# A change to a kernel

A Trainium2 kernel in Tile. Each change is traced through the code before it is run; then its result is given, and at the end why.

## The inputs

From the reference program:

~~~python
D_MODEL = 1024
BATCH = 1
SEQ = 256
DEPTH = 1
CHUNK = 64
GMLP_BLOCK = 128
GMLP_GROUPS = 4
GMLP_WIDTH = D_MODEL
GMLP_GROUP_DIM = GMLP_WIDTH // GMLP_GROUPS
SB_HEADS = 16
SB_HEAD_DIM = 64
SB_WIDTH = SB_HEADS * SB_HEAD_DIM
SB_QBLOCK = 128
D_FF = 2816
N_BRANCHES = 2
D_IN = 2 * GMLP_WIDTH + 3 * SB_WIDTH + N_BRANCHES * D_MODEL
EPS = 1e-6
DEPTH_2 = 2
N_HEADS = 16
HEAD_DIM = D_MODEL // N_HEADS
D_FF_2 = 4 * D_MODEL
N_A_LAYERS = DEPTH_2 // 2
N_B_LAYERS = DEPTH_2 - N_A_LAYERS
MOBA_BLOCK = 256
MOBA_TOPK = 3
MOBA_Q_CHUNK = 16
FOX_Q_BLOCK = 128
RMS_EPS = 1e-6
NEG_INF = -1e30
_drawn_inputs = setup_inputs
def setup_inputs(seed=0):
    out = dict(first_inputs(seed))
    for name, value in second_inputs(seed + 1).items():
        if name != "x":
            out[name + "_2"] = value
    return out
def setup_inputs(seed=0):
    import zlib
    import numpy as np
    out = dict(_drawn_inputs(seed))
    spreads = {}
    factors = {'b_gate': 5.164,
     'gmlp_ln_g': 4.17,
     'gmlp_ln_b': 3.738,
     'ff2_norm': 2.975,
     'attn_norm_2': 8.0,
     'kv_norm_2': 8.0,
     'mlp_norm_2': 3.553,
     'final_norm_2': 2.854}
    for name, (base, spread) in spreads.items():
        noise = np.random.default_rng([zlib.crc32(name.encode()), seed]).standard_normal(out[name].shape)
        drawn = base * np.exp(spread * noise) if base else spread * noise
        out[name] = __import__('jax').numpy.asarray(drawn.astype(out[name].dtype))
    for name, factor in factors.items():
        out[name] = (out[name] * factor).astype(out[name].dtype)
    return out
~~~

## The kernel

This version passes the check below. Parts that the changes do not touch are left out, as marked.

~~~python
from contextlib import ExitStack
import concourse.bass as bass
import concourse.tile as tile
from concourse import mybir
from concourse._compat import with_exitstack
F32 = mybir.dt.float32
F32R = mybir.dt.float32r
BF = mybir.dt.bfloat16
I32 = mybir.dt.int32
AF = mybir.ActivationFunctionType
OP = mybir.AluOpType
AX = mybir.AxisListType
D = 1024
T = 256
DFF = 2816
DFF2 = 4096
EPS = 1e-6
NEG = -1e30
RAW = 6
# ... lines 20 to 30 stand in the diff
def decoder_kernel(
    ctx: ExitStack,
    tc: tile.TileContext,
    x, ff1_norm, ff1_w_gate, ff1_w_up, ff1_w_down, mix_norm, w_in, b_gate, gmlp_ln_g, gmlp_ln_b,
    gmlp_w_s, gmlp_b_s, w_branch_a, w_branch_b, w_out, ff2_norm, ff2_w_gate, ff2_w_up,
    ff2_w_down, final_norm, attn_norm_2, moba_w_qkv_2, fox_w_q_2, w_o_2, kv_norm_2, w_kv_2,
    w_f_2, b_f_2, mlp_norm_2, w_up_2, w_down_2, final_norm_2,
    out,
):
    nc = tc.nc
    V, S, PE = nc.vector, nc.scalar, nc.tensor
    consts = ctx.enter_context(tc.tile_pool(name="consts", bufs=1))
    raws = ctx.enter_context(tc.tile_pool(name="raws", bufs=RAW))
    whis = ctx.enter_context(tc.tile_pool(name="whis", bufs=HI))
    wlos = ctx.enter_context(tc.tile_pool(name="wlos", bufs=LO))
# ... lines 46 to 59 stand in the diff
        return ap.rearrange("p (a b) -> p a b", a=2)
    def bc2(ap):
        return ap[:, None, :].to_broadcast([128, 2, T])
    halves, units, events, before, between = [], [], {}, {}, {}
    def at(u, fn, *a):
        events.setdefault(int(u), []).append((fn, a))
    def pre(u, fn, *a):
        before.setdefault(int(u), []).append((fn, a))
    def mid(u, fn, *a):
        between.setdefault(int(u), []).append((fn, a))
    def add(g):
        g.u0 = len(units)
        hs = []
        for k0 in range(0, g.ktiles, g.kph):
            hs.append(len(halves))
            halves.append((g, k0))
        n = len(hs) - g.stagger
        units.extend((g, [h]) for h in hs[:n])
        if g.stagger:
            units.append((g, hs[n:]))
        g.u1 = len(units) - 1
        return g
    raw_t, hi_t, lo_t = {}, {}, {}
# ... lines 83 to 89 left out
        t = raws.tile([128, g.kph, g.width], F32, name="raw", tag="raw")
        raw_t[h] = t
        off = 0
        for ap, c0, cols in g.srcs:
# ... lines 94 to 99 left out
    def split_hi(n):
        while state["hi"] <= min(n, len(halves) - 1):
            h = state["hi"]
            state["hi"] += 1
            hi_t[h] = whis.tile([128, 1024], F32R, name="whi", tag="whi")
            S.activation(hi_t[h], raw_t[h].rearrange("p k c -> p (k c)"), AF.Copy)
    def split_lo(n):
        while state["lo"] <= min(n, len(halves) - 1):
            h = state["lo"]
            state["lo"] += 1
            lo_t[h] = wlos.tile([128, 1024], F32R, name="wlo", tag="wlo")
            V.tensor_sub(lo_t[h], raw_t.pop(h).rearrange("p k c -> p (k c)"), raw32(hi_t[h]))
            issue_dma()
# ... lines 113 to 119 stand in the diff
            PE.matmul(dst, lhsT, rhs, start=not g.started[b], stop=stop, skip_group_check=True)
            g.started[b] = True
# ... lines 122 to 141 stand in the diff
                mm(b, g.ps[b], xh, hi_t[h][:, col:col + 512], False)
                mm(b, g.ps[b], xh, lo_t[h][:, col:col + 512], False)
            for ch in chs:
                col = kl * g.width + ch * 512
                b = tok * nch + ch
                mm(b, g.ps[b], xl, hi_t[h][:, col:col + 512], last)
        if g.tok:
# ... lines 149 to 174 left out
    ident = consts.tile([128, 128], F32)
    V.tensor_scalar(ident, jp, 0.0, None, op0=OP.is_equal)
# ... lines 177 to 179 left out
    def rows(ap, r, n, dst=gains):
# ... lines 181 to 188 left out
    G_FF1, G_MIX, G_FF2, G_FIN, G_AT, G_KV, G_MLP, G_BG = 0, 8, 16, 24, 32, 48, 56, 72
# ... lines 190 to 201 left out
        for dst, ap, pat in (
                (w_s, gmlp_w_s, [[128, 128], [128 * 128, 4], [1, 128]]),
                (bs_bc, gmlp_b_s, [[0, 128], [128, 4], [1, 128]]),
                (wf_raw, w_f_2, [[16, 128], [128 * 16, 8], [1, 16]]),
                (bf_col, b_f_2, [[1, 16], [1, 1]])):
            nc.sync.dma_start(dst, bass.AP(tensor=ap.tensor, offset=ap.offset, ap=pat))
    gcol = consts.tile([128, 128], F32)
    gfa = consts.tile([128, 8], F32)
    ones = consts.tile([128, 128], F32)
# ... lines 211 to 216 left out
    xT = consts.tile([128, 8, T], F32)
# ... lines 218 to 225 left out
    def late_consts():
# ... lines 227 to 234 left out
        V.tensor_scalar(dist[:, 0:128], dist[:, 256:384], 128.0, None, op0=OP.add)
        V.memset(maskA[:, 0:128], 0.0)
        V.tensor_scalar(maskA[:, 128:256], jp, 0.0, NEG, op0=OP.is_gt, op1=OP.mult)
        V.tensor_scalar(maskA[:, 256:384], jp, 0.0, NEG, op0=OP.is_gt, op1=OP.mult)
    def w_s_prep(ring):
        p = bank(ring)
        for g in range(4):
# ... lines 242 to 274 stand in the diff
            else:
                for j in range(2):
                    k = 2 * b + j
# ... lines 278 to 304 stand in the diff
        def d():
            r = R["r"]
            V.reciprocal(r, r)
            if not two:
                e(r)
# ... lines 310 to 316 stand in the diff
        def d3(ks):
            for k in ks:
                V.scalar_tensor_tensor(xT[:, k, :], xT[:, k, :], gcol[:, G_FIN + k:G_FIN + k + 1], R["r"],
                                       op0=OP.mult, op1=OP.mult)
        def e(r):
            R["bc"] = r
            if cols:
                rq = smalls.tile([128, T], F32, name="rq", tag="rq", bufs=1)
                V.tensor_scalar(rq, r, 0.125, None, op0=OP.mult)
# ... lines 326 to 342 stand in the diff
            pre(v + 4, d)
            for i in range(4):
                pre(v + 5 + i, d3, (2 * i, 2 * i + 1))
        else:
            pre(v + 1, d)
        if cols:
            at(v + 3, f)
    def colsof(base, i=0):
        return gcol[:, base + 8 * i:base + 8 * i + 8]
# ... lines 352 to 446 stand in the diff
        t, ch = divmod(b, 2)
        S.activation(cur["gv"][:, t, ch * 512:(ch + 1) * 512], gv.ps[b], AF.Gelu, scale=R["col"][:, t:t + 1])
# ... lines 449 to 457 stand in the diff
            t, g = divmod(i, 4)
            st = smalls.tile([128, 6], F32, name="st", tag="st", bufs=4)
            V.bn_stats(st, cur["gv"][:, t, g * 256:(g + 1) * 256])
            V.bn_aggr(mv[:, i, :], st)
        rs = smalls.tile([128, 8], F32, name="lnr", tag="lnr", bufs=1)
        S.activation(rs, mv[:, :, 1], AF.Sqrt, bias=eps, scale=1.0)
        V.reciprocal(rs, rs)
        lnp["mv"], lnp["rs"] = mv, rs
    def ln_apply(hf, t):
        for g in (2 * hf, 2 * hf + 1):
            i = 4 * t + g
            xg = cur["gv"][:, t, g * 256:(g + 1) * 256]
            V.tensor_scalar(xg, xg, lnp["mv"][:, i, 0:1], lnp["rs"][:, i:i + 1],
                            op0=OP.subtract, op1=OP.mult)
        c = slice(hf * 512, (hf + 1) * 512)
# ... lines 473 to 481 stand in the diff
                PE.matmul(p[:, (2 * j + n) * 128:(2 * j + n + 1) * 128],
# ... lines 483 to 506 stand in the diff
        cur.pop(("qk", gi), None)
        for i in range(2):
            t = v2(temp(name="qkt")[:, :512])
            V.tensor_mul(t, v2(g.ps[i]), bc2(R["q"] if i == 0 else R["bc"]))
            S.activation(qk[:, 2 * i], t, AF.Copy)
            ts.append(t)
        def b():
            for i in range(2):
                V.tensor_sub(qk[:, 2 * i + 1], ts[i], raw32(qk[:, 2 * i]))
            cur["qk", gi] = qk
# ... lines 517 to 522 left out
    def qkv_groups(ring, wq, q0, wk, k0, wv, v0, kin, slots, vslot, wait=0):
        def xin(k, nt):
            return hn_in(k, nt) if nt < 2 else kin(k, nt)
        qs = []
        def qk(gi):
            g = add(Group(ring, [(wq, q0 + 256 * gi, 256), (wk, k0 + 256 * gi, 256)], 8, xin))
            g.ev = max(g.u1, qs[0].u0 + wait + gi if qs else g.u0 + wait)
            at(g.ev, qk_evac, g.ev, g, gi, slots)
            qs.append(g)
        def vg(ch):
            g = add(Group(ring, [(wv, v0 + 512 * ch, 512)], 8, kin, tok=True))
            at(g.u1, v_evac, g, ch, vslot)
            vs.append(g)
        vs = []
        qk(0)
        qk(1)
        vg(0)
        qk(2)
        vg(1)
        qk(3)
        return qs, vs
    def pair_units(qs, vs, step, lag, first=1):
# ... lines 545 to 554 left out
    def pv(u, p, w, O, name):
        vv = cur["v"]
        for h in range(2):
            c = (2 * p + h) * 64
            PE.matmul(O[64 * h:64 * h + 64, 0:256], vv[:, 0, c:c + 64], w[:, h * 384:h * 384 + 256],
                      start=True, stop=False, skip_group_check=True)
        for h in range(2):
# ... lines 562 to 572 stand in the diff
            for h in range(2):
                rw = slice(64 * h, 64 * h + 64)
                PE.matmul(banks[h][:, c:c + n], left[i][rw, cl:cl + 128], right[j][rw, cr:cr + n],
                          start=start and i + j == 0, stop=i == 1, skip_group_check=True)
# ... lines 577 to 584 stand in the diff
        for h in range(2):
            PE.matmul(v2(hb[h])[:, :, 0:128], identb, maskS, start=False, stop=True, skip_group_check=True)
            V.tensor_scalar(a[:, h * 384:h * 384 + 384], hb[h][:, :384], 30.0, None, op0=OP.min)
        sb[p, "a"] = a
    def stick_2(p):
        a = sb[p, "a"]
        S.activation(a, a, AF.Exp)
        S.activation(a, a, AF.Ln, bias=one)
    def stick_2b(p):
        hb = sb[p]
# ... lines 595 to 604 left out
    def stick_3(p):
        hb = sb[p]
        w = temp(name="sw")
        for h in range(2):
            o = h * 384
            for i, s in enumerate(sb[p, "s"]):
                PE.matmul(hb[h][:, :384], tri, s[:, o:o + 384], start=False, stop=False, skip_group_check=True)
            for i, s in enumerate(sb[p, "s"]):
                PE.matmul(hb[h][:, 128:256], nones, s[:, o + 256:o + 384], start=False, stop=i == 1,
                          skip_group_check=True)
            S.activation(w[:, o:o + 384], hb[h][:, :384], AF.Exp)
# ... lines 616 to 630 stand in the diff
        at(u + 3, stick_3, p)
        at(u + 4, stick_4, u + 4, p)
    def brA_evac(g, i, b):
        n0 = 4 * i + 2 * b
        ga = cur["gate", 0][:, n0:n0 + 2, :]
        V.tensor_mul(ga, ga, v2(g.ps[b]))
    for i, g in enumerate(brA):
        for b in range(2):
# ... lines 639 to 669 stand in the diff
        mx = smalls.tile([128, 2, 2], F32, name="mx", tag="mx", bufs=3)
        for h in range(2):
            if ct is not None:
                PE.matmul(hb[h][:, 128:384], identb, maskF, start=False, stop=True, skip_group_check=True)
            ts = terms(2 * p + h)
            for j, (a, b) in enumerate(((0, 256), (256, 384))):
                V.tensor_tensor_reduce(s[:, h * 384 + a:h * 384 + b], hb[h][:, a:b], ts[j], scale=1.0,
# ... lines 677 to 684 left out
    def soft_2(p):
# ... lines 686 to 688 left out
        cols = ((0, 256), (256, 384), (384, 640), (640, 768))
# ... lines 690 to 697 left out
    def soft_3(p):
        hb = sb[p]
# ... lines 700 to 712 left out
    def moba_bias(h):
# ... lines 714 to 718 left out
            bt = cur["bias", 3] = consts.tile([128, 384], F32, name="bias15")
        V.scalar_tensor_tensor(bt, dist, -slopes[h], maskA, op0=OP.mult, op1=OP.add)
    def moba_terms(h):
        bt = cur["bias", h // 5][:, h % 5, :] if h < 15 else cur["bias", 3]
        return bt[:, :256], bt[:, 256:]
    def fox_terms(h):
        ncb = cur["ncb"][h // 8][:, h % 8, :]
        return ncb, ncb[:, :128]
    def soft_attention(qs, vs, ring, name, terms, first, ct=None):
        for p, u in enumerate(pair_units(qs, vs, 2, 2, first)):
            at(u, soft_1, ring, p, terms, ct)
            at(u, soft_2, p)
# ... lines 731 to 782 stand in the diff
        fx["p"] = p
    def fox_f2():
        fv, av = temp(name="f")[:16, :T], temp(name="fa")[:16, :T]
        V.tensor_mul(fv, fx["p"][:16, :T], R["bc"][:16, :])
        V.tensor_scalar(fv, fv, bf_col[:, 0:1], None, op0=OP.add)
        V.tensor_scalar(av, fv, -30.0, None, op0=OP.max)
        S.activation(av, av, AF.Exp, scale=-1.0)
        S.activation(av, av, AF.Ln, bias=one[:16])
# ... lines 791 to 793 left out
    def fox_f3():
        fv, av = fx["f"]
        cpad = fx["cpad"]
        V.scalar_tensor_tensor(fv, av, -1.0, fv, op0=OP.mult, op1=OP.min)
        V.tensor_tensor_scan(cpad[:16, :T], one[:16].to_broadcast([16, T]), fv, 0.0, OP.mult, OP.add)
        V.tensor_scalar(cpad[:16, T:512], cpad[:16, :T], -1.0, None, op0=OP.mult)
        ch, cl = temp(F32R, name="cph"), temp(F32R, name="cpl")
        split(ch[:, :T], cl[:, :T], cpad[:, T:512])
# ... lines 802 to 808 stand in the diff
        for t in range(2):
            V.tensor_copy(ct[:, 1 - t, :], p[:, t * 128:t * 128 + 16])
        cur["ct"] = ct
# ... lines 812 to 819 stand in the diff
                    PE.matmul(p[:, i * T:(i + 1) * T], sel[:, h, :], s[:, :T], start=c == 0, stop=c == 1,
                              skip_group_check=True)
            dst = cur["ncb"][b // 4][:, 2 * b % 8:2 * b % 8 + 2, :]
            S.activation(dst, v2(p), AF.Copy)
    u = qs[0].u0
    at(u, fox_f0)
    at(u + 2, fox_f1)
    pre(u + 5, S.preload_act_table_set, "natural_log_exp_and_others")
    pre(u + 5, fox_f2)
    pre(u + 7, fox_f3)
# ... lines 830 to 854 stand in the diff
        for t in range(2):
            sss.append(smalls.tile([128, 3], F32, name="ss", tag="ss", bufs=2))
            rs.append(smalls.tile([128, 1], F32, name="fr", tag="fr", bufs=2))
            V.memset(sss[t], 0.0)
        def add(t, hf, n=1):
            w = 512 // n
            for i in range(n):
                c = hf * 512 + i * w
                xh = fin["x"][:, t, c:c + w]
                V.tensor_add(xh, xh, last.ps[2 * t + hf][:, i * w:(i + 1) * w])
                S.activation(fin["sq"][:, c:c + w], xh, AF.Square, accum_out=sss[t][:, hf + i:hf + i + 1])
# ... lines 866 to 894 left out
    at(last.u1 - 3, S.preload_act_table, AF.Sqrt)
    at(last.u1, finish)
    issue_dma()
    load_x(256, 256)
    issue_dma()
    load_x(512, 512)
# ... lines 901 to 912 stand in the diff
        state["hi"] = state["lo"] = 1
        wh, wl = whis.tile([128, 1024], F32R, name="whi", tag="whi"), wlos.tile([128, 1024], F32R, name="wlo", tag="wlo")
# ... lines 915 to 925 stand in the diff
                PE.transpose(xps[b][:, j * T + t * 128:j * T + (t + 1) * 128],
                             x_in[:, t, k * 128:(k + 1) * 128], ident)
    def x_bank(b, whi=(), wlo=()):
        if b not in xps:
# ... lines 930 to 943 stand in the diff
    x_turn(0)
    PE.transpose(p[:, :128], gains0[:, :128], ident)
    V.tensor_copy(gcol[:, 0:8], p[:, 0:8])
    warm_up(6)
    x_bank(0, *first_half())
    issue_dma()
    x_bank(1)
    warm_up(6)
    def x_keep():
        for b in range(4):
            if b % 2:
# ... lines 955 to 964 stand in the diff
    at(2, load_consts)
    at(6, all_gains)
    for u in range(len(units)):
        for fn, a in before.get(u, []):
            fn(*a)
        split_hi(units[u][1][-1] + HI - 2)
        split_lo(units[u][1][-1] + LO - 2)
        for fn, a in between.get(u, []):
            fn(*a)
        unit_mm(u)
        for fn, a in events.get(u, []):
# ... lines 976 to 985 left out
def kernel(**inputs):
# ... lines 987 to 993 left out
    for name in _INS:
        a = _np.ascontiguousarray(inputs[name])
        arrays[f"in_{name}_dram"] = a
        args.append(nc.dram_tensor(f"in_{name}_dram", a.shape, _mybir.dt.from_np(a.dtype), kind="ExternalInput").ap())
    for i, (shape, dtype) in enumerate(_OUTS):
        dt = _mybir.dt.from_np(_np.dtype(dtype))
        args.append(nc.dram_tensor(f"out_{i}_dram", shape, dt, kind="ExternalOutput").ap())
# ... lines 1001 to 1005 left out
~~~

## The check

Each version is built for the chip and then run in the instruction-level simulator with its race detector on. The run must end, and the outputs must be finite and agree with the reference within bounds. A version can fail by a data race, a semaphore race, a deadlock, NaN or inf, wrong values, a read of memory that it has not written, or a refusal by the build. The simulator fills memory that was never written with NaN and refuses most reads of bytes that still belong to an earlier tile. Tile gives a tile its slot at its first write; tiles of one tag take their slots in the order in which the code first writes them, while other ready work may be reordered; a deadlock over slots is found when the kernel is built.

## Change 1, to the kernel above

~~~diff
--- before.py
+++ after.py
@@ -20,11 +20,11 @@
 HI = 5
 LO = 4
 class Group:
-    def __init__(self, ring, srcs, ktiles, xin, tok=False, stagger=0):
+    def __init__(self, ring, srcs, ktiles, xin, tok=False, stagger=0, wide=False):
         self.ring, self.srcs, self.ktiles, self.xin = ring, srcs, ktiles, xin
-        self.tok, self.stagger = tok, stagger
+        self.tok, self.stagger, self.wide = tok, stagger, wide
         self.width = sum(c for _, _, c in srcs)
-        self.banks = self.width // 256
+        self.banks = self.width // (128 if wide else 256)
         self.kph = 1024 // self.width
         self.ps = None
 @with_exitstack
@@ -46,14 +46,20 @@
     big = ctx.enter_context(tc.tile_pool(name="big", bufs=1))
     tmps = ctx.enter_context(tc.tile_pool(name="tmps", bufs=9))
     smalls = ctx.enter_context(tc.tile_pool(name="smalls", bufs=4))
-    psum = ctx.enter_context(tc.tile_pool(name="psum", bufs=4, space=bass.MemoryType.PSUM))
+    psum = ctx.enter_context(tc.tile_pool(name="psum", bufs=2, space=bass.MemoryType.PSUM))
     ctx.enter_context(tc.manual_schedule())
     def slot(i, shape, dt=F32, name="slot"):
         return big.tile(shape, dt, name=f"{name}{i}", tag=f"s{i}")
     def temp(dt=F32, name="tmp"):
         return tmps.tile([128, 768], dt, name=name, tag="tmp")
+    def banks2(ring):
+        return psum.tile([128, 2, 512], F32, name=f"ps{ring}", tag=f"ps{ring}")
     def bank(ring):
-        return psum.tile([128, 512], F32, name=f"ps{ring}", tag=f"ps{ring}")
+        return banks2(ring)[:, 0, :]
+    def flip(ring):
+        return {"A": "B", "B": "A"}[ring]
+    def both(ap):
+        return ap.rearrange("p a t -> p (a t)")
     def raw32(ap):
         return ap.bitcast(F32)
     def v2(ap):
@@ -113,7 +119,8 @@
     def unit_mm(u):
         g, hs = units[u]
         if g.ps is None:
-            g.ps = [bank(g.ring) for _ in range(g.banks)]
+            g.pairs = [banks2(g.ring) for _ in range(g.banks // 2)]
+            g.ps = [t[:, i, :] for t in g.pairs for i in range(2)]
             g.started = [False] * g.banks
         seq = [(h, kl) for h in hs for kl in range(g.kph)]
         def mm(b, dst, lhsT, rhs, stop):
@@ -122,20 +129,30 @@
         def ws(h, kl, b, parts=(0, 1, 2)):
             k = halves[h][1] + kl
             last = k == g.ktiles - 1
+            if g.wide:
+                col = kl * g.width + b * 128
+                wh, wl = hi_t[h][:, col:col + 128], lo_t[h][:, col:col + 128]
+                x = g.xin(k, b)
+                if len(parts) == 3:
+                    mm(b, g.ps[b][:, :T], wl, x[:, 0, :], False)
+                    mm(b, g.ps[b], wh, both(x), last)
+                for i in parts if len(parts) == 1 else ():
+                    mm(b, g.ps[b][:, T:] if i == 1 else g.ps[b][:, :T], wl if i == 2 else wh,
+                       x[:, int(i == 1), :], False)
+                return
             for j in range(2):
                 nt = 2 * b + j
                 col = kl * g.width + nt * 128
                 wh, wl = hi_t[h][:, col:col + 128], lo_t[h][:, col:col + 128]
-                xh, xl = g.xin(k, nt)
+                x = g.xin(k, nt)
                 dst = g.ps[b][:, j * T:(j + 1) * T]
                 for i in parts:
-                    mm(b, dst, wl if i == 2 else wh, xl if i == 1 else xh, last and j == 1 and i == 2)
+                    mm(b, dst, wl if i == 2 else wh, x[:, int(i == 1), :], last and j == 1 and i == 2)
         def tsm(h, kl, tok, chs):
             k = halves[h][1] + kl
             last = k == g.ktiles - 1
             nch = g.width // 512
-            xh, xl = g.xin(k, 0)
-            xh, xl = xh[:, tok * 128:(tok + 1) * 128], xl[:, tok * 128:(tok + 1) * 128]
+            xh, xl = (g.xin(k, 0)[:, i, tok * 128:(tok + 1) * 128] for i in range(2))
             for ch in chs:
                 col = kl * g.width + ch * 512
                 b = tok * nch + ch
@@ -242,33 +259,44 @@
             PE.transpose(p[:, g * 128:(g + 1) * 128], w_s[:, g, :], ident)
         V.tensor_copy(wmT, p.rearrange("p (g t) -> p g t", g=4))
         V.memset(wmT[64:128, :, 0:64], 0.0)
-    def hn_tiles():
-        return (big.tile([128, 8, T], F32R, name="hnh", tag="hnh"),
-                big.tile([128, 8, T], F32R, name="hnl", tag="hnl"))
-    def scaled(dst, src, cols, k):
-        hh, hl = dst
-        S.activation(hh[:, k, :], src, AF.Copy, scale=cols[:, k:k + 1])
-        V.scalar_tensor_tensor(hl[:, k, :], src, cols[:, k:k + 1], raw32(hh[:, k, :]),
-                               op0=OP.mult, op1=OP.subtract)
+    def hn_tile():
+        return [big.tile([128, 8, 2, T], F32R, name="hn", tag="hn")]
+    def part(ts, k, i, n=1):
+        per = 8 // len(ts) if len(ts) == 1 else 4
+        v = ts[k // per][:, k % per:k % per + n, i, :]
+        return v if n > 1 else v[:, 0, :]
+    def xpair(ts, k):
+        per = 8 // len(ts) if len(ts) == 1 else 4
+        return ts[k // per][:, k % per]
     def split(hi, lo, src):
         S.activation(hi, src, AF.Copy)
         V.tensor_sub(lo, src, raw32(hi))
-    def resid(g, alpha, outs, banks):
-        for b in banks:
-            xb = xT[:, 2 * b:2 * b + 2, :]
-            V.scalar_tensor_tensor(xb, v2(g.ps[b]), alpha, xb, op0=OP.mult, op1=OP.add)
-            for k in (2 * b, 2 * b + 1):
-                for (hh, _), cols in outs:
-                    S.activation(hh[:, k, :], xT[:, k, :], AF.Copy, scale=cols[:, k:k + 1])
-        for b in banks:
-            for k in (2 * b, 2 * b + 1):
-                for (hh, hl), cols in outs:
-                    V.scalar_tensor_tensor(hl[:, k, :], xT[:, k, :], cols[:, k:k + 1], raw32(hh[:, k, :]),
-                                           op0=OP.mult, op1=OP.subtract)
+    def gather(g, p, name="gs"):
+        t = v2(temp(name=name)[:, :512])
+        S.activation(t, g.pairs[p][:, :, T:], AF.Copy)
+        V.tensor_add(t, g.pairs[p][:, :, :T], t)
+        return t
+    def resid(g, p, n0, alpha, outs):
+        xb = xT[:, n0:n0 + 2, :]
+        if g.wide:
+            t = v2(temp(name="rs")[:, :512])
+            S.activation(t, g.pairs[p][:, :, T:], AF.Copy)
+            V.scalar_tensor_tensor(xb, t, alpha, xb, op0=OP.mult, op1=OP.add)
+            src = g.pairs[p][:, :, :T]
+        else:
+            src = v2(g.ps[p])
+        V.scalar_tensor_tensor(xb, src, alpha, xb, op0=OP.mult, op1=OP.add)
+        for k in (n0, n0 + 1):
+            for ts, cols in outs:
+                S.activation(part(ts, k, 0), xT[:, k, :], AF.Copy, scale=cols[:, k:k + 1])
+        for k in (n0, n0 + 1):
+            for ts, cols in outs:
+                V.scalar_tensor_tensor(part(ts, k, 1), xT[:, k, :], cols[:, k:k + 1], raw32(part(ts, k, 0)),
+                                       op0=OP.mult, op1=OP.subtract)
     R = {}
-    def squares(cols=None):
+    def squares(half, cols=None):
         sq = []
-        for b in range(4):
+        for b in (2 * half, 2 * half + 1):
             t = temp(name="sq")
             if cols is None:
                 S.activation(v2(t[:, :512]), xT[:, 2 * b:2 * b + 2, :], AF.Square)
@@ -278,27 +306,28 @@
                     S.activation(t[:, j * T:(j + 1) * T], xT[:, k, :], AF.Square, scale=cols[:, k:k + 1])
             sq.append(t[:, :512])
         return sq
-    def add_up(acc, sq):
-        V.tensor_add(sq[0], sq[0], sq[1])
-        V.tensor_add(sq[2], sq[2], sq[3])
-        V.tensor_add(sq[0], sq[0], sq[2])
-        V.tensor_add(acc, sq[0][:, :T], sq[0][:, T:])
-    def norm_at(u, ring, two=False, cols=False):
+    def norm_at(u, ring, two=False, cols=False, u0=None, fring=None):
         n = 512 if two else T
-        def a():
+        gains_of = (None, gcol[:, G_FIN:G_FIN + 8]) if two else (None,)
+        def a0():
             R.clear()
-            R["sq"] = squares()
             R["acc"] = smalls.tile([128, 2, T], F32, name="acc", tag="acc", bufs=1)
+            R["half"] = []
+            for c in gains_of:
+                sq = squares(0, c)
+                V.tensor_add(sq[0], sq[0], sq[1])
+                R["half"].append(sq[0])
+        def a1():
+            R["sq"] = [squares(1, c) for c in gains_of]
         def b():
-            add_up(R["acc"][:, 0, :], R["sq"])
-            if two:
-                R["sq"] = squares(gcol[:, G_FIN:G_FIN + 8])
-        def b2():
-            add_up(R["acc"][:, 1, :], R["sq"])
+            for i, (h, sq) in enumerate(zip(R["half"], R["sq"])):
+                V.tensor_add(sq[0], sq[0], sq[1])
+                V.tensor_add(h, h, sq[0])
+                V.tensor_add(R["acc"][:, i, :], h[:, :T], h[:, T:])
         def c():
             p = bank(ring)
             R["p"] = p
-            PE.matmul(p[:, :n], ones, R["acc"].rearrange("p a t -> p (a t)")[:, :n], start=True, stop=True)
+            PE.matmul(p[:, :n], ones, both(R["acc"])[:, :n], start=True, stop=True)
             r = smalls.tile([128, T], F32, name="rstd", tag="rstd", bufs=2)
             S.activation(r, p[:, :T], AF.Sqrt, bias=eps, scale=1.0 / D)
             R["r"] = r
@@ -310,7 +339,7 @@
         def d2():
             r = smalls.tile([128, T], F32, name="rstd2", tag="rstd", bufs=2)
             S.activation(r, R["p"][:, :T], AF.Copy, scale=EPS)
-            V.tensor_add(r, r, R["p"][:, T:])
+            V.tensor_add(r, r, R["p"][:, T:2 * T])
             S.activation(r, r, AF.Sqrt, bias=eps2, scale=1.0 / D)
             V.reciprocal(r, r)
             e(r)
@@ -326,17 +355,16 @@
                 R["q"] = rq
         def f():
             r = R["bc"]
-            p = bank(ring)
+            p = bank(fring or ring)
             for t in range(2):
                 PE.transpose(p[:, t * 128:(t + 1) * 128], r[:, t * 128:(t + 1) * 128], ident)
             rc = smalls.tile([128, 2], F32, name="rcol", tag="rcol", bufs=2)
             V.tensor_copy(rc, p[:, :T].rearrange("p (t c) -> p t c", t=2)[:, :, 0])
             R["col"] = rc
-        pre(u + 1, a)
-        pre(u + 2, b)
-        if two:
-            pre(u + 3, b2)
-        v = u + 4 if two else u + 3
+        pre(u if u0 is None else u0, a0)
+        pre(u + 1, a1)
+        mid(u + 1, b)
+        v = u + 3 if two else u + 2
         at(v, c)
         if two:
             pre(v + 1, d2)
@@ -352,95 +380,103 @@
     A, B = "A", "B"
     cur = {}
     def hn_in(k, nt):
-        return cur["hn"][0][:, k, :], cur["hn"][1][:, k, :]
+        return xpair(cur["hn"], k)
     def fixed_in(name):
         def f(k, nt):
-            h, l = cur[name]
-            assert (id(h), k) in ready, (name, k)
-            return h[k // 8][:, k % 8, :], l[k // 8][:, k % 8, :]
+            ts = cur[name]
+            assert (id(ts), k) in ready, (name, k)
+            return xpair(ts, k)
         return f
     ready = set()
-    def hidden(name, his, los):
+    def hidden(name, slots):
         def mk():
-            cur[name] = ([slot(i, [128, 8, T], F32R, name=name + "h") for i in his],
-                         [slot(i, [128, 8, T], F32R, name=name + "l") for i in los])
+            cur[name] = [slot(i, [128, 4, 2, T], F32R, name=name) for i in slots]
         return mk
-    def hid(name, nt):
-        h, l = cur[name]
-        return h[nt // 8][:, nt % 8:nt % 8 + 2, :], l[nt // 8][:, nt % 8:nt % 8 + 2, :]
-    def put_hidden(u, name, nt, src, fin=None):
-        hv, lv = hid(name, nt)
+    def put_hidden(u, name, nt, src):
+        ts = cur[name]
         def lo():
-            V.tensor_sub(lv, src, raw32(hv))
-            ready.update((id(cur[name][0]), nt + j) for j in range(2))
-        S.activation(hv, src, AF.Copy)
+            V.tensor_sub(part(ts, nt, 1, 2), src, raw32(part(ts, nt, 0, 2)))
+            ready.update((id(ts), nt + j) for j in range(2))
+        S.activation(part(ts, nt, 0, 2), src, AF.Copy)
         pre(u + 1, lo)
-    def swiglu_evac(u, g, n0, bg, bu, name):
-        r = bc2(R["bc"])
-        t, w = temp(name="gt"), temp(name="ut")
-        tv, uv = v2(t[:, :512]), v2(w[:, :512])
-        V.tensor_mul(tv, v2(g.ps[bg]), r)
-        V.tensor_mul(uv, v2(g.ps[bu]), r)
-        S.activation(tv, tv, AF.Silu)
-        def b():
-            V.tensor_mul(uv, uv, tv)
-            put_hidden(u + 1, name, n0, uv)
-        pre(u + 1, b)
-    def ffn(ring, name, wg, wu, wd, his, los):
-        other = {A: B, B: A}
+    def ffn(ring, name, wg, wu, wd, slots):
         r, first = ring, None
-        for i in range(6):
-            c0 = 512 * i
-            w = min(512, DFF - c0)
-            g = add(Group(r, [(wg, c0, w), (wu, c0, w)], 8, hn_in))
+        for i in range(DFF // 256):
+            g = add(Group(r, [(wg, 256 * i, 256), (wu, 256 * i, 256)], 8, hn_in, wide=True))
             if first is None:
                 first = g
-                at(g.u0, hidden(name, his, los))
-                norm_at(g.u0 or 2, other[r])
-            nb = g.banks // 2
-            for b in range(nb):
-                at(g.u1 + b, swiglu_evac, g.u1 + b, g, 4 * i + 2 * b, b, nb + b, name)
-            r = other[r]
-        return add(Group(r, [(wd, 0, D)], DFF // 128, fixed_in(name), stagger=2))
+                at(g.u0, hidden(name, slots))
+                norm_at(g.u0 or 1, flip(r), u0=None if g.u0 else 2)
+            def gate(g=g):
+                tv = g.gate = gather(g, 0, "gt")
+                V.tensor_mul(tv, tv, bc2(R["bc"]))
+                S.activation(tv, tv, AF.Silu)
+            def up(g=g):
+                uv = g.up = gather(g, 1, "ut")
+                V.tensor_mul(uv, uv, bc2(R["bc"]))
+            def prod(g=g, i=i):
+                V.tensor_mul(g.up, g.up, g.gate)
+                put_hidden(g.ev + 2, name, 2 * i, g.up)
+            g.ev = max(g.u1, 4)
+            at(g.ev, gate)
+            at(g.ev + 1, up)
+            pre(g.ev + 2, prod)
+            r = flip(r)
+        return down(r, wd, DFF // 128, fixed_in(name))
+    def down(r, w, ktiles, xin, stagger=2):
+        return [add(Group((r, flip(r))[i], [(w, 512 * i, 512)], ktiles, xin, stagger=i * stagger, wide=True))
+                for i in range(2)]
     g1, u1, d1 = ff1_w_gate[0], ff1_w_up[0], ff1_w_down[0]
-    ff1 = ffn(A, "ffa", g1, u1, d1, (1, 2, 3), (4, 5, 6))
-    def resid_to(g, alpha, bases):
-        def f():
-            outs = []
-            cur["hn"] = hn_tiles()
+    ff1 = ffn(A, "ffa", g1, u1, d1, (1, 2, 3, 4, 5, 6))
+    def resid_to(gs, alpha, bases, second=(8, 2)):
+        outs = []
+        def mk():
+            cur["hn"] = hn_tile()
             outs.append((cur["hn"], bases[0]()))
+        def mk2():
             if len(bases) > 1:
-                cur["hn2"] = (slot(6, [128, 8, T], F32R, name="kvh"), slot(7, [128, 8, T], F32R, name="kvl"))
+                cur["hn2"] = [slot(i, [128, 4, 2, T], F32R, name="kv") for i in second]
                 outs.append((cur["hn2"], bases[1]()))
-            resid(g, alpha, outs, (0, 1))
-            at(g.u1 + 1, resid, g, alpha, outs, (2, 3))
-        at(g.u1, f)
+        first = gs[0]
+        at(first.u1, mk)
+        at(first.u1, mk2)
+        for i in range(4):
+            g = gs[i // 2 if len(gs) > 1 else 0]
+            p = i % 2 if len(gs) > 1 else i
+            at(g.u1 + (p if len(gs) > 1 else i // 2), lambda g=g, p=p, i=i: resid(g, p, 2 * i, alpha, outs))
     resid_to(ff1, 0.5, [lambda: colsof(G_MIX)])
     win = w_in[0]
-    gates = [add(Group((B, A)[i], [(win, 5120 + i * D, D)], 8, hn_in)) for i in range(2)]
-    norm_at(gates[0].u0, A, cols=True)
+    r = flip(ff1[1].ring)
+    gates = []
+    for i in range(4):
+        gates.append(add(Group(r, [(win, 5120 + i * 512, 512)], 8, hn_in, wide=True)))
+        r = flip(r)
+    norm_at(gates[0].u0, flip(gates[0].ring), cols=True, fring=gates[0].ring)
     at(gates[0].u0 + 1, late_consts)
-    at(gates[0].u0 + 1, w_s_prep, A)
+    at(gates[0].u0 + 1, w_s_prep, flip(gates[0].ring))
     lnp = {}
     def ln_load():
         lnp["t"] = slot(2, [128, 2, D], name="lnp")
         for i, ap in enumerate((gmlp_ln_g, gmlp_ln_b)):
             S.dma_start(lnp["t"][:, i, :], bass.AP(tensor=ap.tensor, offset=ap.offset, ap=[[0, 128], [1, D]]))
     at(gates[0].u0 + 3, ln_load)
-    def gate_evac(g, i, b):
-        if b == 0:
+    def gate_evac(g, q, p):
+        i, nt = q // 2, 4 * (q % 2) + 2 * p
+        if nt == 0:
             cur["gate", i] = slot((0, 7)[i], [128, 8, T], name="gate")
-        t = temp(name="gl")
-        V.tensor_mul(v2(t[:, :512]), v2(g.ps[b]), bc2(R["bc"]))
+        t = gather(g, p, "gl")
+        V.tensor_mul(t, t, bc2(R["bc"]))
         for j in range(2):
-            nt = 2 * b + j
-            S.activation(cur["gate", i][:, nt, :], t[:, j * T:(j + 1) * T], AF.Sigmoid,
-                         bias=gcol[:, G_BG + 8 * i + nt:G_BG + 8 * i + nt + 1])
-    for i, g in enumerate(gates):
-        for b in range(4):
-            at(g.u1 + (b + 1) // 2, gate_evac, g, i, b)
-    gv = add(Group(B, [(win, D, D)], 8, hn_in, tok=True))
-    gu = add(Group(A, [(win, 0, D)], 8, hn_in))
+            S.activation(cur["gate", i][:, nt + j, :], t[:, j, :], AF.Sigmoid,
+                         bias=gcol[:, G_BG + 8 * i + nt + j:G_BG + 8 * i + nt + j + 1])
+    for q, g in enumerate(gates):
+        for p in range(2):
+            at(g.u1 + p, gate_evac, g, q, p)
+    gv = add(Group(r, [(win, D, D)], 8, hn_in, tok=True))
+    gu = []
+    for i in range(2):
+        r = flip(r)
+        gu.append(add(Group(r, [(win, 512 * i, 512)], 8, hn_in, wide=True)))
     def gv_evac(b):
         if b == 0:
             cur["gv"] = slot(8, [128, 2, D], name="gv")
@@ -449,9 +485,9 @@
     def gu_evac(b):
         if b == 0:
             cur["u"] = slot(1, [128, 8, T], name="u")
-        t = temp(name="ul")
-        V.tensor_mul(v2(t[:, :512]), v2(gu.ps[b]), bc2(R["bc"]))
-        S.activation(cur["u"][:, 2 * b:2 * b + 2, :], v2(t[:, :512]), AF.Gelu)
+        t = gather(gu[b // 2], b % 2, "ul")
+        V.tensor_mul(t, t, bc2(R["bc"]))
+        S.activation(cur["u"][:, 2 * b:2 * b + 2, :], t, AF.Gelu)
     def ln_stats():
         mv = smalls.tile([128, 8, 2], F32, name="mv", tag="mv", bufs=1)
         for i in range(8):
@@ -473,9 +509,11 @@
         xt = cur["gv"][:, t, c]
         V.tensor_mul(xt, xt, lnp["t"][:, 0, c])
         V.tensor_add(xt, xt, lnp["t"][:, 1, c])
+    SP = r
     def spatial_pe(b):
-        p = bank(A)
-        cur["sp", b] = p
+        if b % 2 == 0:
+            cur["sp"] = banks2(SP)
+        p = cur["sp", b] = cur["sp"][:, b % 2, :]
         for j in range(2):
             ct = 2 * b + j
             for n in range(2):
@@ -483,24 +521,24 @@
                           cur["gv"][:, n, ct * 128:(ct + 1) * 128], wmT[:, b, :], start=True, stop=True)
     def spatial_evac(u, b):
         if b == 0:
-            cur["ya"] = (slot(3, [128, 8, T], F32R, name="yah"), slot(4, [128, 8, T], F32R, name="yal"))
+            cur["ya"] = [slot(i, [128, 4, 2, T], F32R, name="ya") for i in (3, 4)]
         t = temp(name="sm")
         V.tensor_add(t[:, :512].rearrange("p (a b) -> p a b", a=4),
                      cur["sp", b].rearrange("p (a b) -> p a b", a=4),
                      bs_bc[:, b, None, :].to_broadcast([128, 4, 128]))
         V.tensor_mul(v2(t[:, :512]), v2(t[:, :512]), cur["u"][:, 2 * b:2 * b + 2, :])
-        yh, yl = (y[:, 2 * b:2 * b + 2, :] for y in cur["ya"])
+        yh, yl = (part(cur["ya"], 2 * b, i, 2) for i in range(2))
         S.activation(yh, v2(t[:, :512]), AF.Copy)
         mid(u, V.tensor_sub, yl, v2(t[:, :512]), raw32(yh))
     for b in range(4):
         at(gv.u1 + (b + 1) // 2, gv_evac, b)
-        at(gu.u1 + (b + 1) // 2, gu_evac, b)
+        at(gu[b // 2].u1 + b % 2, gu_evac, b)
     pre(gv.u1 + 4, ln_stats)
     for i in range(4):
         pre(gv.u1 + 5 + i, ln_apply, i // 2, i % 2)
     for b in range(4):
-        at(gu.u1 + 2 + b, spatial_pe, b)
-        pre(gu.u1 + 4 + b, spatial_evac, gu.u1 + 4 + b, b)
+        at(gu[1].u1 + 2 + b, spatial_pe, b)
+        pre(gu[1].u1 + 4 + b, spatial_evac, gu[1].u1 + 4 + b, b)
     def qk_evac(u, g, gi, slots):
         qk = slot(slots[gi % 2], [128, 4, 2, T], F32R, name="qk")
         ts = []
@@ -562,11 +600,11 @@
             c = (2 * p + h) * 64
             PE.matmul(O[64 * h:64 * h + 64, 128:256], vv[:, 1, c:c + 64], w[:, h * 384 + 256:h * 384 + 384],
                       start=False, stop=True, skip_group_check=True)
-        oh, ol = cur[name]
-        S.activation(oh[0][:, p, :], O[:, 0:256], AF.Copy)
+        ts = cur[name]
+        S.activation(part(ts, p, 0), O[:, 0:256], AF.Copy)
         def lo():
-            V.tensor_sub(ol[0][:, p, :], O[:, 0:256], raw32(oh[0][:, p, :]))
-            ready.add((id(oh), p))
+            V.tensor_sub(part(ts, p, 1), O[:, 0:256], raw32(part(ts, p, 0)))
+            ready.add((id(ts), p))
         pre(u + 1, lo)
     def scores(banks, c, n, left, right, cl, cr, start):
         for i, j in ((0, 0), (0, 1), (1, 0)):
@@ -577,8 +615,9 @@
     sb = {}
     def stick_1(ring, p):
         qh, ql, kh, kl = qk_of(p)
-        hb = [bank(ring), bank(ring)]
-        sb[p] = hb
+        hb = banks2(ring)
+        sb[p, "2"] = hb
+        sb[p] = hb = [hb[:, 0, :], hb[:, 1, :]]
         scores(hb, 0, 256, (kh, kl), (qh, ql), 0, 0, True)
         scores(hb, 256, 128, (kh, kl), (qh, ql), 128, 128, False)
         a = temp(name="za")
@@ -616,15 +655,16 @@
         sb[p, "w"] = w
     def stick_4(u, p):
         pv(u, p, sb[p, "w"], sb[p][0], "yb")
-    qs, vs = qkv_groups(B, win, 2048, win, 3072, win, 4096, hn_in, (6, 8), 5)
-    at(qs[0].u1, hidden("yb", (1,), (2,)))
-    brA = [add(Group(B, [(w_branch_a[0], 512 * i, 512)], 8,
-                     lambda k, nt: (cur["ya"][0][:, k, :], cur["ya"][1][:, k, :]))) for i in range(2)]
-    brB = add(Group(B, [(w_branch_b[0], 0, D)], 8, fixed_in("yb"), stagger=2))
+    QR = flip(SP)
+    qs, vs = qkv_groups(QR, win, 2048, win, 3072, win, 4096, hn_in, (6, 8), 5)
+    at(qs[0].u1, hidden("yb", (1, 2)))
+    brA = [add(Group(QR, [(w_branch_a[0], 512 * i, 512)], 8, lambda k, nt: xpair(cur["ya"], k)))
+           for i in range(2)]
+    brB = add(Group(QR, [(w_branch_b[0], 0, D)], 8, fixed_in("yb"), stagger=2))
     pus = pair_units(qs, vs, 3, 3, 10)
     at(pus[0], S.preload_act_table_set, "natural_log_exp_and_others")
     for p, u in enumerate(pus):
-        at(u, stick_1, A, p)
+        at(u, stick_1, SP, p)
         at(u, stick_2, p)
         pre(u + 1, stick_2b, p)
         pre(u + 2, stick_2c, p)
@@ -639,31 +679,32 @@
             at(g.u1, brA_evac, g, i, b)
     def brB_evac(banks):
         if banks[0] == 0:
-            cur["mg"] = ([slot(3, [128, 8, T], F32R, name="mgh")], [slot(4, [128, 8, T], F32R, name="mgl")])
+            cur["mg"] = [slot(i, [128, 4, 2, T], F32R, name="mg") for i in (3, 4)]
         ts = []
+        mg = cur["mg"]
         def lo(i):
             b = banks[i]
-            V.tensor_sub(hid("mg", 2 * b)[1], ts[i], raw32(hid("mg", 2 * b)[0]))
-            ready.update((id(cur["mg"][0]), 2 * b + j) for j in range(2))
+            V.tensor_sub(part(mg, 2 * b, 1, 2), ts[i], raw32(part(mg, 2 * b, 0, 2)))
+            ready.update((id(mg), 2 * b + j) for j in range(2))
         for i, b in enumerate(banks):
             tv = v2(temp(name="mt")[:, :512])
             V.tensor_mul(tv, cur["gate", 1][:, 2 * b:2 * b + 2, :], v2(brB.ps[b]))
             if i:
                 lo(i - 1)
             V.tensor_add(tv, tv, cur["gate", 0][:, 2 * b:2 * b + 2, :])
-            S.activation(hid("mg", 2 * b)[0], tv, AF.Copy)
+            S.activation(part(mg, 2 * b, 0, 2), tv, AF.Copy)
             ts.append(tv)
         lo(1)
     at(brB.u1, brB_evac, (0, 1))
     at(brB.u1 + 1, brB_evac, (2, 3))
-    wout = add(Group(A, [(w_out[0], 0, D)], 8, fixed_in("mg"), stagger=2))
+    wout = down(SP, w_out[0], 8, fixed_in("mg"))
     resid_to(wout, 1.0, [lambda: colsof(G_FF2)])
-    ff2 = ffn(B, "ffb", ff2_w_gate[0], ff2_w_up[0], ff2_w_down[0], (5, 6, 7), (8, 0, 1))
+    ff2 = ffn(flip(wout[1].ring), "ffb", ff2_w_gate[0], ff2_w_up[0], ff2_w_down[0], (5, 6, 7, 8, 0, 1))
     resid_to(ff2, 0.5, [lambda: gfa])
     def soft_1(ring, p, terms, ct=None):
         qh, ql, kh, kl = qk_of(p)
-        hb = [bank(ring), bank(ring)]
-        sb[p] = hb
+        hb = banks2(ring)
+        sb[p] = hb = [hb[:, 0, :], hb[:, 1, :]]
         scores(hb, 0, 256, (qh, ql), (kh, kl), 128, 0, True)
         scores(hb, 256, 128, (qh, ql), (kh, kl), 0, 0, False)
         s = temp(name="sc")
@@ -731,52 +772,53 @@
             (at if any(g.ev == u + 1 for g in qs) else mid)(u + 1, soft_2b, p)
             at(u + 2, soft_3, p)
             at(u + 3, soft_4, u + 3, p, name)
-    def mlp(ring, name, w, his, los):
-        other = {A: B, B: A}
+    def mlp(ring, name, w, slots):
         r = ring
-        for i in range(4):
-            g = add(Group(r, [(w, D * i, D)], 8, hn_in))
+        for i in range(8):
+            g = add(Group(r, [(w, 512 * i, 512)], 8, hn_in, wide=True))
             if i == 0:
-                at(g.u0, hidden(name, his, los))
-                norm_at(g.u0, other[r])
-            def evac(g=g, i=i, b=0):
-                t = temp(name="rl")
-                tv = v2(t[:, :512])
-                V.scalar_tensor_tensor(tv, v2(g.ps[b]), 0.0, bc2(R["bc"]), op0=OP.max, op1=OP.mult)
+                at(g.u0, hidden(name, slots))
+                norm_at(g.u0, flip(r))
+            def evac(g=g, i=i, p=0):
+                tv = gather(g, p, "rl")
+                V.scalar_tensor_tensor(tv, tv, 0.0, bc2(R["bc"]), op0=OP.max, op1=OP.mult)
                 S.activation(tv, tv, AF.Square)
-                pre(g.u1 + b + 1, put_hidden, g.u1 + b + 1, name, 8 * i + 2 * b, tv)
-            for b in range(4):
-                at(g.u1 + b, evac, g, i, b)
-            r = other[r]
+                pre(g.u1 + p + 1, put_hidden, g.u1 + p + 1, name, 4 * i + 2 * p, tv)
+            for p in range(2):
+                at(g.u1 + p, evac, g, i, p)
+            r = flip(r)
         return r
     for h in range(16):
-        at(ff2.u0 + 1 + h, moba_bias, h)
+        at(ff2[0].u0 - 43 + h, moba_bias, h)
     wqkv = moba_w_qkv_2[0]
-    qs, vs = qkv_groups(A, wqkv, 0, wqkv, D, wqkv, 2 * D, hn_in, (1, 7), 0, wait=7)
-    norm_at(qs[0].u0, B, two=True, cols=True)
-    at(qs[0].u1, hidden("oa", (8,), (5,)))
-    wo = add(Group(A, [(w_o_2[0], 0, D)], 8, fixed_in("oa"), stagger=2))
-    soft_attention(qs, vs, B, "oa", moba_terms, 8)
-    resid_to(wo, 1.0, [lambda: colsof(G_MLP)])
-    r = mlp(B, "ma", w_up_2[0], (2, 3, 4, 0), (1, 6, 7, 5))
-    dn = add(Group(r, [(w_down_2[0], 0, D)], 32, fixed_in("ma"), stagger=2))
+    r = flip(ff2[1].ring)
+    qs, vs = qkv_groups(r, wqkv, 0, wqkv, D, wqkv, 2 * D, hn_in, (1, 7), 0, wait=7)
+    norm_at(qs[0].u0, flip(r), two=True, cols=True)
+    at(qs[0].u1, hidden("oa", (8, 5)))
+    wo = add(Group(r, [(w_o_2[0], 0, D)], 8, fixed_in("oa"), stagger=2))
+    soft_attention(qs, vs, flip(r), "oa", moba_terms, 8)
+    resid_to([wo], 1.0, [lambda: colsof(G_MLP)])
+    r = mlp(flip(r), "ma", w_up_2[0], (2, 3, 4, 0, 1, 6, 7, 5))
+    dn = down(r, w_down_2[0], 32, fixed_in("ma"))
     resid_to(dn, 1.0, [lambda: colsof(G_AT, 1), lambda: colsof(G_KV)])
     def kv_in(k, nt):
-        return cur["hn2"][0][:, k, :], cur["hn2"][1][:, k, :]
-    qs, vs = qkv_groups(A, fox_w_q_2[0], 0, w_kv_2, 0, w_kv_2, D, kv_in, (0, 1), 8, wait=5)
-    norm_at(qs[0].u0, B, cols=True)
+        return xpair(cur["hn2"], k)
+    FR = flip(dn[1].ring)
+    FP = flip(FR)
+    qs, vs = qkv_groups(FR, fox_w_q_2[0], 0, w_kv_2, 0, w_kv_2, D, kv_in, (0, 1), 6, wait=5)
+    norm_at(qs[0].u0, FP, cols=True)
     fx = {}
     def fox_f0():
-        fx["wf"] = wf = slot(2, [128, 2, 8, 128], F32R, name="wf")
+        fx["wf"] = wf = slot(7, [128, 2, 8, 128], F32R, name="wf")
         nc.gpsimd.memset(raw32(wf), 0.0)
         split(wf[:, 0, :, 0:16], wf[:, 1, :, 0:16], wf_raw)
         fx["sel"] = sel = slot(3, [128, 16, 128], F32R, name="sel")
         V.tensor_copy(sel, ident[:, 0:16, None].to_broadcast([128, 16, 128]))
     def fox_f1():
         wf = fx["wf"]
-        p = bank(B)
+        p = bank(FP)
         for k in range(8):
-            h, l = kv_in(k, 0)
+            h, l = (kv_in(k, 0)[:, i, :] for i in range(2))
             PE.matmul(p[:, :T], wf[:, 0, k, :], h, start=k == 0, stop=False, skip_group_check=True)
             PE.matmul(p[:, :T], wf[:, 0, k, :], l, start=False, stop=False, skip_group_check=True)
             PE.matmul(p[:, :T], wf[:, 1, k, :], h, start=False, stop=k == 7, skip_group_check=True)
@@ -802,7 +844,7 @@
         fx["cc"] = (fx["sel"], ch, cl)
     def fox_f3b():
         cpad = fx["cpad"]
-        p = bank(B)
+        p = bank(FP)
         for t in range(2):
             PE.transpose(p[:, t * 128:(t + 1) * 128], cpad[:, t * 128:(t + 1) * 128], ident)
         ct = smalls.tile([128, 2, 16], F32, name="ct", tag="ct", bufs=1)
@@ -812,8 +854,9 @@
         cur["ncb"] = [slot(4, [128, 8, T], name="ncb"), slot(5, [128, 8, T], name="ncb")]
     def fox_f4(j):
         sel, ch, cl = fx["cc"]
+        p2 = banks2(FP)
         for b in range(2 * j, 2 * j + 2):
-            p = bank(B)
+            p = p2[:, b % 2, :]
             for i in range(2):
                 h = 2 * b + i
                 for c, s in enumerate((ch, cl)):
@@ -830,25 +873,25 @@
     at(u + 9, fox_f3b)
     for j in range(4):
         at(u + 9 + j, fox_f4, j)
-    at(u + 11, hidden("ob", (2,), (3,)))
-    wo = add(Group(A, [(w_o_2[1], 0, D)], 8, fixed_in("ob"), stagger=2))
-    soft_attention(qs, vs, B, "ob", fox_terms, 12, True)
-    resid_to(wo, 1.0, [lambda: colsof(G_MLP, 1)])
-    r = mlp(B, "mb", w_up_2[1], (8, 0, 1, 4), (5, 6, 7, 3))
+    at(u + 11, hidden("ob", (7, 3)))
+    wo = add(Group(FR, [(w_o_2[1], 0, D)], 8, fixed_in("ob"), stagger=2))
+    soft_attention(qs, vs, FP, "ob", fox_terms, 12, True)
+    resid_to([wo], 1.0, [lambda: colsof(G_MLP, 1)])
+    r = mlp(FP, "mb", w_up_2[1], (8, 0, 1, 4, 5, 6, 7, 3))
     last = add(Group(r, [(w_down_2[1], 0, D)], 32, fixed_in("mb"), tok=True, stagger=4))
     fin = {}
     def x_back():
         fin["x"] = slot(2, [128, 2, D], name="xtok")
-        fin["g"] = big.tile([128, D], F32, name="fing", tag="hnh")
-        fin["sq"] = big.tile([128, D], F32, name="finsq", tag="hnl")
+        gs = big.tile([128, 2, D], F32, name="fings", tag="hn")
+        fin["g"], fin["sq"] = gs[:, 0, :], gs[:, 1, :]
         S.dma_start(fin["g"], bass.AP(tensor=final_norm_2.tensor, offset=final_norm_2.offset,
                                       ap=[[0, 128], [1, D]]))
-        for b in range(4):
-            t, hf = divmod(b, 2)
-            p = bank(A)
-            for k in range(4):
-                PE.transpose(p[:, k * 128:(k + 1) * 128], xT[:, hf * 4 + k, t * 128:(t + 1) * 128], ident)
-            V.tensor_copy(fin["x"][:, t, hf * 512:(hf + 1) * 512], p)
+        for t in range(2):
+            p = banks2(flip(last.ring))
+            for hf in range(2):
+                for k in range(4):
+                    PE.transpose(p[:, hf, k * 128:(k + 1) * 128], xT[:, hf * 4 + k, t * 128:(t + 1) * 128], ident)
+            V.tensor_copy(fin["x"][:, t, :], both(p))
     at(last.u0 + 6, x_back)
     def finish():
         sss, rs, ys = [], [], {}
@@ -901,12 +944,12 @@
     for _ in range(RAW - 2):
         issue_dma()
     S.preload_act_table(AF.Copy)
-    p = bank(A)
-    warm = bank(A)
+    warm2 = banks2(A)
+    p, warm = warm2[:, 0, :], warm2[:, 1, :]
     def warm_up(n):
         for _ in range(n):
             PE.transpose(warm[:, :128], ident, ident)
-    cur["hn"] = hn_tiles()
+    cur["hn"] = hn_tile()
     xps = {}
     def first_half():
         g = halves[0][0]
@@ -915,11 +958,13 @@
         hi_t[0], lo_t[0] = wh, wl
         wh, wl = (t.rearrange("p (k c) -> p k c", c=g.width) for t in (wh, wl))
         w = raw_t.pop(0)
-        parts = [slice(i * 256, i * 256 + 256) for i in range(g.banks)]
+        parts = [slice(i * 128, i * 128 + 128) for i in range(g.banks)]
         return ([lambda c=c: S.activation(wh[:, :, c], w[:, :, c], AF.Copy) for c in parts],
                 [lambda c=c: V.tensor_sub(wl[:, :, c], w[:, :, c], raw32(wh[:, :, c])) for c in parts])
     def x_turn(b):
-        xps[b] = bank(B)
+        if b % 2 == 0:
+            xps["2"] = banks2(B)
+        xps[b] = xps["2"][:, b % 2, :]
         for t in range(2):
             for j in range(2):
                 k = 2 * b + j
@@ -930,14 +975,14 @@
             x_turn(b)
         p = xps[b]
         for j in range(2):
-            S.activation(cur["hn"][0][:, 2 * b + j, :], p[:, j * T:(j + 1) * T], AF.Copy,
+            S.activation(part(cur["hn"], 2 * b + j, 0), p[:, j * T:(j + 1) * T], AF.Copy,
                          scale=gcol[:, 2 * b + j:2 * b + j + 1])
         for fn in whi:
             fn()
         for j in range(2):
             k = 2 * b + j
-            V.scalar_tensor_tensor(cur["hn"][1][:, k, :], p[:, j * T:(j + 1) * T], gcol[:, k:k + 1],
-                                   raw32(cur["hn"][0][:, k, :]), op0=OP.mult, op1=OP.subtract)
+            V.scalar_tensor_tensor(part(cur["hn"], k, 1), p[:, j * T:(j + 1) * T], gcol[:, k:k + 1],
+                                   raw32(part(cur["hn"], k, 0)), op0=OP.mult, op1=OP.subtract)
         for fn in wlo:
             fn()
     warm_up(10)
@@ -955,10 +1000,10 @@
                 V.tensor_copy(xT[:, 2 * b:2 * b + 2, :], v2(xps[b]))
             else:
                 S.activation(xT[:, 2 * b:2 * b + 2, :], v2(xps[b]), AF.Copy)
-    for i, fn in ((2, x_keep), (2, lambda: x_bank(3)), (1, lambda: x_bank(2))):
+    for i, fn in ((1, x_keep), (1, lambda: x_bank(3)), (0, lambda: x_bank(2))):
         events.setdefault(i, []).insert(0, (fn, ()))
     def all_gains():
-        p = bank(B)
+        p = bank(A)
         PE.transpose(p[:, :128], gains, ident)
         V.tensor_copy(gcol[:, 8:128], p[:, 8:128])
         V.tensor_mul(gfa, gcol[:, G_FIN:G_FIN + 8], gcol[:, G_AT:G_AT + 8])
~~~

### Trace

1. The diff, in order.
- `Group` gains `wide`: banks = width // 128.
- PSUM pool: bufs 4 to 2, tiles now `[128, 2, 512]`; `bank` is half of one.
- `unit_mm`: a wide path, x as one `[128, 2, T]` pair.
- `hn` tiles merged under one tag; `part`, `xpair`, `gather`, `resid` are new or reworked.
- `norm_at` is split into halves and ends one unit earlier.
- `ffn`, `down`, gates, `gu`, `mlp`: 512-wide groups on alternating rings.
- Spatial, stick, soft and fox use pairs; slots of ya, yb, mg, oa, kv, ob and v are relaid.
- `moba_bias` is issued earlier; `x_back` and the start use pairs.

2. PSUM space. A tile is 2·512·4 = 4096 bytes, two banks. Tags psA and psB with 2 buffers each make 8 banks, exactly PSUM. Each half `[:, i, :]` is one 2 KiB bank, so every matmul output stays in one bank. A 4-bank group takes both pairs of its ring, so earlier tiles of that ring must be finished by then.

3. Wide arithmetic. First trip, k=0: `mm(b, g.ps[b][:, :T], wl, x[:, 0, :], False)` starts the bank; then `wh` against `both(x)` writes 512 columns with start false. Do columns 256–511 get stale data? The Trainium skill's PSUM page says a first matmul clears the bits over the whole bank and a clear bit means overwrite, so the right half is overwritten and the left accumulates. The bank ends as left = lo·xh + hi·xh, right = hi·xl. `gather` adds both halves; `resid` adds alpha times each. The three products of the old code survive. With a single part, the three cases write the same halves. The calls of `ws` are in left-out lines.

4. Operands. `gather` copies `pairs[p][:, :, T:]` with ScalarE, then adds with one PSUM and one SBUF input. The skill states that a Vector instruction may take only one PSUM tensor input; this and the `scalar_tensor_tensor` calls in `resid` obey it. Writes go to SBUF. Reading two banks by one instruction is supported.

5. Start. Group 0 has units 0–3 with k = 2u, 2u+1. `x_bank(0)` and `x_bank(1)` precede the loop; `x_bank(2)` runs after unit 0 and `x_bank(3)` after unit 1, so units 2 and 3 find k=4..7. Inserting at position 0 puts `x_bank(3)` ahead of `x_keep`. Norm a0 and a1 run at pre(2), b at mid(2), c at 3, d at pre(4); gate at event 4 finds `R["bc"]`. `first_half` cuts 4·128 = 512 columns, the whole width. Ring B holds two x pairs until unit 1, then c's bank at 3, then group 1 at 4. Ring A: `warm2`'s printed uses end before unit 0 and group 0 is gathered at 4 and 5, so `all_gains` with `bank(A)` at 6 finds room.

6. First ffn: 11 groups, units 0–43; the last is on A with gathers at 43 and 44, product at pre(45), lo at pre(46). Down on B is 44–54 (11 halves), on A 55–64. Is k=21 ready? It is read at 54, after 46. `part` with 6 tiles indexes 21//4 = 5, in range. Residuals fall at 54, 55, 64, 65. The new hn tile replaces one whose last read was unit 43. Gates start at 65: a0 squares k=0..3 (done at 55), a1 at pre(66) squares k=4..7 (done at event 65). Closed.

7. Gates to spatial. Gates B, A, B, A are 65–80; `w_s_prep` on A at 66 and c on A at 67 follow the residual at 65; f takes B at 70, after gathers at 68 and 69. gv is B 81–88, read by 90; gu is A 89–92 and B 93–96, read by 97. Spatial takes B pairs at 98 and 100, with evacuations at pre(100)..pre(103). Closed with two slots.

8. Stick. qkv runs on A, one pair per group, each evacuated by its last unit. A stick pair lives from u to pre(u+5), the next come at u+3 and u+6: at most two live. yb in slots 1 and 2 is written after `u` (last read pre(103)) and lnp. mg follows ya in 3 and 4. wout on B is 136–139 and on A 140–142; `brB_evac` at 135 marks k=0..3 and at 136 k=4..7, before units 136 and 138. The assertion holds.

9. ff2 starts at 143, down at 187 on A and 198–207 on B. `moba_bias` at 187−43+h gives 144..159. Could its slots still be busy? The allocation lines are left out; the printed users of 2, 3 and 4 end with wout at 142, and ffb avoids them.

10. The two-output norm at 208: c at 211 on B, after residual 208; d2 at pre(212) reads `T:2 * T`, inside 512 columns; qk evacuation at 215 uses its result. Temporaries: a0 takes four (two kept), resid one, a1 four: nine in all, and not all are live together. With wait 7, qk pair 0 ends at event 215 and group 1 at 216; the third pair begins at unit 216, when the first is free. Soft pairs last u to pre(u+4) with step 2: two live.

11. Second layer. ma has 32 k in eight slots; dn is B 271–286, A 287–301. kv takes slots (8, 2) while ma's first four k sit in slot 2. Is slot 2 overwritten early? `resid` writes k=0..3 at 286 and 287, which is slot 8; slot 2 is first written at 301, after dn[1] read ma's k=0..3 at 287–288. This closes by order.

12. Fox, u=302: wf in 7, sel in 3, ncb 4 and 5, qk 0 and 1, v 6, kv 8 and 2: all distinct. ob (7, 3) is written after `fox_f1` at 304 and, in slot 3, after `fox_f4` at 314. Ring A uses: c and `fox_f1` at 304 (two pairs), `fox_f2` at pre(307) ends one, f at 307, then f3b and f4 finish inside their events.

13. End. mb avoids slot 2; `last` is on A, `x_back` takes two B pairs, read at once. `fings` fits the hn tag, and hn's last reader is before 365. Its halves g and sq are disjoint.

14. Weighing: no printed line shows a deadlock, stale read or lost product. The riskiest new access is kv in slot 2, closed by the write at 301 after the read at 288. What remains is the unseen part calls and builder limits. The forecast is a pass.

Verdict before the run: it passes the check (chance of passing: 83 in 100).

### Result

The version passed the check. It also gave the right result on a Trainium2 chip.

## Why change 1 passed

A near version deadlocked:

~~~text
DeadlockException: Deadlock detected!
Tile psB_450 (needed by I-451, InstMatmult from kernel.py::1007) is waiting for a slot of tag 'psB' (without tag= or offset=, a tile's tag is its name) of pool 'psum' (bufs=2); all of that tag's slots are held by psB_375, psB_376.
Tile raw_459 (needed by I-460, InstDMACopy from kernel.py::101) is waiting for a slot of tag 'raw' (without tag= or offset=, a tile's tag is its name) of pool 'raws' (bufs=6); all of that tag's slots are held by raw_254, raw_307, raw_344, raw_372, raw_402, raw_431.
If the tiles on a line above must be live at the same time, raise bufs= for their tag or give some of them another tag.
[cut]
~~~

From that version to this one:

~~~diff
--- before.py
+++ after.py
@@ -1004,5 +1004,5 @@
         events.setdefault(i, []).insert(0, (fn, ()))
     def all_gains():
-        p = bank(B)
+        p = bank(A)
         PE.transpose(p[:, :128], gains, ident)
         V.tensor_copy(gcol[:, 8:128], p[:, 8:128])
~~~

The most fragile place is `p = bank(A)` in `all_gains`, run by `at(6, all_gains)`. PSUM tags now have two slots, each tile a pair of banks. A wide ffn group has four banks, so `g.pairs` takes both slots of its ring.

Group 0 (A) covers units 0–3. Its gathers run at events 4 and 5, because `g.ev = max(g.u1, 4)`. Group 1 (B) covers units 4–7 and is gathered at events 7 and 8. At event 6, ring A is therefore free and ring B is full; A is needed again only at unit 8.

The near version has `p = bank(B)` there, its only difference. Its message says psB_450, needed by a matmul, waits while psB_375 and psB_376 hold all slots. By the hunk's numbering, line 1007 is the transpose in `all_gains`, so psB_450 is its tile; psB_375 and psB_376 are group 1's two pairs, which the code makes together in `g.pairs` and which hold ring B from unit 4. The transpose is written ahead of group 1's remaining matmuls, whose gathers alone would free those slots. The raw line is likely a consequence: weight tiles pile up behind it.

In the earlier kernel `bank(B)` was safe: the first group on A covered units 0–7, so B had no group at event 6. The rule, tiles held until their last access against `bufs=2` with the written order fixed by `manual_schedule`, comes from the code and the message. The near version was refused at build, so it gave no program.

The trace in hindsight. Step 5 decided it: it found that "group 0 is gathered at 4 and 5, so `all_gains` with `bank(A)` at 6 finds room". It also placed group 1 on B at unit 4, which is the collision the near version meets. Recounted unit ranges agree: gates 65–80, wout 136–142, second ffn down 187–207, dn 271–301, last from 365.

Steps 9 and 14 left doubts on omitted lines: the slots of the moba bias tiles, the partial-part calls of `ws`, and builder limits. Step 8's stick timing also rests on `pair_units`, which is left out. The passing run and the correct chip result settle these for this version.

To carry over. When a change moves the units at which a group takes every slot of its PSUM tag, list for each helper tile the unit at which it is taken and which group holds that ring then, one-off start-up helpers such as `all_gains` included.
